# A change to a kernel

A Trainium2 kernel in raw Bass. Each change is traced through the code before it is run; then its result is given, and at the end why.

## The inputs

From the reference program:

~~~python
D_MODEL = 1024
BATCH = 1
SEQ = 512
DEPTH = 1
DEC_BATCH = 8
DEC_SEQ = 1
PAST_LEN = 4096
PAGE_SIZE = 128
D_A = D_MODEL
D_B = D_MODEL
D_C = D_MODEL
K_A = 3
K_B = 31
CHUNK = 128
C_GROUPS = 8
C_HEAD = D_C // C_GROUPS
N_BRANCH = 3
SPLIT_WIDTHS = (D_A, D_A, D_A, D_B, D_B, D_C, D_C, N_BRANCH * D_MODEL)
D_IN_TOTAL = 3 * D_A + 2 * D_B + 2 * D_C + N_BRANCH * D_MODEL
N_EXPERTS = 16
N_EXPERT_GROUPS = 4
EXPERTS_PER_GROUP = N_EXPERTS // N_EXPERT_GROUPS
TOP_K = 2
D_EXPERT = D_MODEL // 2
ALPHA = (2 * DEPTH) ** 0.25
BETA = (8 * DEPTH) ** -0.25
LN_EPS = 1e-5
kernel_name = 'parallel_conv_chunkmlp_moe_decode_step'
_drawn_inputs = setup_inputs
def setup_inputs(seed: int = 0) -> dict:
    key = jax.random.key(seed)
    ks = iter(jax.random.split(key, 40))
    f32 = jnp.float32
    def nrm(shape, scale):
        return jax.random.normal(next(ks), shape, f32) * scale
    return {
        'x_prompt': nrm((BATCH, SEQ, D_MODEL), 1.0),
        'x_sample': nrm((DEC_BATCH, DEC_SEQ, D_MODEL), 1.0),
        'state_conv_a': nrm((DEPTH, DEC_BATCH, K_A - 1, D_A), 1.0),
        'state_conv_b': nrm((DEPTH, DEC_BATCH, K_B - 1, D_B), 1.0),
        'w_in': nrm((DEPTH, D_MODEL, D_IN_TOTAL), D_MODEL ** -0.5),
        'conv_a_w': nrm((DEPTH, K_A, D_A), K_A ** -0.5),
        'w_a_out': nrm((DEPTH, D_A, D_MODEL), BETA * D_A ** -0.5),
        'conv_b_w': nrm((DEPTH, K_B, D_B), K_B ** -0.5),
        'conv_b_bias': nrm((DEPTH, D_B), 0.02),
        'norm_b_g': 1.0 + nrm((DEPTH, D_B), 0.1),
        'norm_b_b': nrm((DEPTH, D_B), 0.02),
        'w_b_out': nrm((DEPTH, D_B, D_MODEL), BETA * D_B ** -0.5),
        'v_norm_g': 1.0 + nrm((DEPTH, D_C), 0.1),
        'v_norm_b': nrm((DEPTH, D_C), 0.02),
        'w_spatial': nrm((DEPTH, C_GROUPS, CHUNK, CHUNK), CHUNK ** -0.5),
        'b_spatial': 1.0 + nrm((DEPTH, C_GROUPS, CHUNK), 0.1),
        'w_c_out': nrm((DEPTH, D_C, D_MODEL), BETA * D_C ** -0.5),
        'w_o': nrm((DEPTH, D_MODEL, D_MODEL), BETA * D_MODEL ** -0.5),
        'ln1_g': 1.0 + nrm((DEPTH, D_MODEL), 0.1),
        'ln1_b': nrm((DEPTH, D_MODEL), 0.02),
        'router_w': nrm((D_MODEL, N_EXPERTS), D_MODEL ** -0.5),
        'router_b': nrm((N_EXPERTS,), 0.01),
        'expert_w_gate': nrm((DEPTH, N_EXPERTS, D_MODEL, D_EXPERT), D_MODEL ** -0.5),
        'expert_w_up': nrm((DEPTH, N_EXPERTS, D_MODEL, D_EXPERT), D_MODEL ** -0.5),
        'expert_w_down': nrm((DEPTH, N_EXPERTS, D_EXPERT, D_MODEL), BETA * D_EXPERT ** -0.5),
        'ln2_g': 1.0 + nrm((DEPTH, D_MODEL), 0.1),
        'ln2_b': nrm((DEPTH, D_MODEL), 0.02),
    }
def setup_inputs(seed=0):
    import zlib
    import numpy as np
    out = dict(_drawn_inputs(seed))
    spreads = {}
    factors = {'norm_b_b': 8.0, 'v_norm_b': 2.778, 'ln2_b': 2.816, 'conv_b_bias': 3.829}
    for name, (base, spread) in spreads.items():
        noise = np.random.default_rng([zlib.crc32(name.encode()), seed]).standard_normal(out[name].shape)
        drawn = base * np.exp(spread * noise) if base else spread * noise
        out[name] = __import__('jax').numpy.asarray(drawn.astype(out[name].dtype))
    for name, factor in factors.items():
        out[name] = (out[name] * factor).astype(out[name].dtype)
    return out
~~~

## The kernel

This version passes the check below. Parts that the changes do not touch are left out, as marked.

~~~python
from contextlib import ExitStack
import concourse.bass as bass
from concourse import mybir
F32 = mybir.dt.float32
F32R = mybir.dt.float32r
BF16 = mybir.dt.bfloat16
I32 = mybir.dt.int32
ALU = mybir.AluOpType
ACT = mybir.ActivationFunctionType
AX = mybir.AxisListType
P = 128
D = 1024
KB = D // P
TP, TS = 512, 8
T = TP + TS
HALF = T // 2
NTB = 5
KA, KC = 3, 31
E, EF = 16, 512
FB = EF // P
GROUPS, PER_GROUP = 4, 4
CH = 4
CW = D * FB // CH
BY_POOL = {"gate": (), "up": (), "down": ()}
N_RING = 6
RING_AT = {"gate": (0, 1, 2, 3), "up": (4, 5, 0, 1), "down": (2, 3, 4, 5), "last": (0, 1, 2, 3)}
C = 96
PASSES = -(-T // C)
TURN = [PER_GROUP * (t % GROUPS) + t // GROUPS for t in range(E)]
EARLY = E - GROUPS
ALPHA = 2.0 ** 0.25
EPS = 1e-5
A_BG, A_CG, A_H, B_VAL, B_GATE, C_U, C_V, G_A, G_B, G_C = (D * i for i in range(10))
R_CONVB, R_CONVA, R_BIAS, R_NBG, R_NBB, R_VG, R_VB, R_L1G, R_L1B, R_STA = 0, 31, 34, 35, 36, 37, 38, 39, 40, 41
NROWS = R_STA + 2 * TS
N_S1 = 0
N_GA = N_S1 + 6 * KB
N_U = N_GA + 2 * KB
N_GC = N_U + KB
N_GB = N_GC + 2 * KB
N_WO = N_GB + 2 * KB
N_END = N_WO + KB
ROUNDS = [("rows", 1), ("sb0", 0), ("sb1", 1), ("ws0", 0), ("ws1", 1),
# ... lines 44 to 48 left out
DONE = {name: i + 1 for i, (name, _) in enumerate(ROUNDS)}
TILE = dict(ROUNDS)
BEFORE = {name: next((n for n, t in reversed(ROUNDS[:i]) if t == tile), None) for i, (name, tile) in enumerate(ROUNDS)}
class Tally:
    def __init__(self, eng, sem, start=0):
        self.eng, self.sem, self.base, self.n, self.var = eng, sem, start, 0, None
    def inc(self, ins):
        ins.then_inc(self.sem, 1)
        self.n += 1
    def value(self, lag=0):
        now = self.base + self.n - lag
        return now if self.var is None else self.var + now
    def wait(self, lag=0):
        self.eng.wait_ge(self.sem, self.value(lag))
    def enter(self, i, per):
        self.outer, self.per, self.var, self.n0 = self.n, per, i * per, self.n
    def leave(self, count):
        assert self.n - self.n0 == self.per, (self.n - self.n0, self.per)
        self.var, self.n = None, self.n0 + self.per * count
def rep(ap, axis, n):
    v = ap.unsqueeze(axis)
    shape = list(v.shape)
    shape[axis] = n
    return v.to_broadcast(shape)
def build(nc, x_prompt, x_sample, state_conv_a, state_conv_b, w_in, conv_a_w, w_a_out, conv_b_w, conv_b_bias,
# ... lines 74 to 76 left out
    h_rows = nc.dram_tensor("h_rows", (T, D), F32, kind="Internal").ap()
    y_rows = nc.dram_tensor("y_rows", (PASSES * E * C, D), F32, kind="Internal").ap()
# ... lines 79 to 86 left out
    with ExitStack() as ctx:
        U = KB * T * 4
# ... lines 89 to 91 left out
        def region(name, size):
            at[name] = cursor[0]
            cursor[0] += (size + 31) // 32 * 32
# ... lines 95 to 97 left out
        def place(name, where, shape, dt=F32, plus=0):
            return nc.alloc_sbuf_tensor_at(name, shape, dt, offset=at[where] + plus)
        def sb(name, shape, dt=F32):
            size = 1
            for n in shape[1:]:
                size *= n
            region(name, size * (2 if dt == BF16 else 4))
            return place(name, name, shape, dt)
        def sem(name):
            return ctx.enter_context(nc.semaphore(name))
# ... lines 108 to 127 left out
        WB = KB * EF * 4
# ... lines 129 to 134 left out
        ring = place("ring", "RING", [P, N_RING, CW], F32R)
        y_a = place("y_a", "X_HI", [P, NTB, D])
        h_back = place("h_back", "X_HI", [P, NTB, D], plus=NTB * D * 4)
        y_b = place("y_b", "Q_HI", [P, NTB, D])
        ln2_rows = place("ln2_rows", "Q_HI", [P, 2, D], plus=NTB * D * 4)
        ev = [sb(f"ev{i}", [P, T]) for i in range(5)]
# ... lines 141 to 187 left out
        stats = sb("stats", [P, 2, 2, 6])
        agg = sb("agg", [P, 2, 4])
        assert cursor[0] <= nc.sbuf_usable_end - 64, (cursor[0], nc.sbuf_usable_end)
        pr = [ctx.enter_context(nc.psum_tensor(f"pr{i}", [P, 2, 512], F32)) for i in range(2)]
        work = [ctx.enter_context(nc.psum_tensor(f"work{i}", [P, 2, 512], F32)) for i in range(2)]
# ... lines 193 to 235 left out
        MATRICES = ("gate", "up", "down")
        class Pass:
            def __init__(self, tag):
                self.onehot_ready, self.ids_mm, self.ids_ready = sem(tag + "onehot"), sem(tag + "ids_mm"), sem(tag + "ids_ready")
                self.gathered = sem(tag + "gathered")
                self.turned, self.hs_hi_ready, self.hs_lo_ready = sem(tag + "turned"), sem(tag + "hs_hi"), sem(tag + "hs_lo")
                self.landed = {k: [sem(tag + f"{k}_in{i}") for i in range(3)] for k in MATRICES}
                self.hi = {k: sem(tag + f"{k}_hi") for k in MATRICES}
                self.lo_dve = {k: sem(tag + f"{k}_lo_dve") for k in MATRICES}
                self.lo_pool = {k: sem(tag + f"{k}_lo_pool") for k in MATRICES}
                self.done = {k: sem(tag + f"{k}_done") for k in MATRICES}
                self.silu_ready, self.u_ready, self.y_ready = sem(tag + "silu"), sem(tag + "u"), sem(tag + "y_ready")
                self.u_turned, self.u_hi_ready, self.u_lo_ready = sem(tag + "u_turned"), sem(tag + "u_hi"), sem(tag + "u_lo")
                self.stored = sem(tag + "stored")
        first, further = Pass("first_"), Pass("more_")
        block = ctx.enter_context(nc.Block())
        READ = {"rows": (setup_done, 1), "sb0": (setup_done, 2), "sb1": (setup_done, 3),
# ... lines 253 to 258 left out
        def work_wait(eng, name):
            if BEFORE[name]:
                eng.wait_ge(*READ[BEFORE[name]])
        def further_passes(eng):
            eng.wait_ge(count_ready, 1)
            return eng.value_load(count_i[0:1, 0:1], min_val=0, max_val=T)
        def each_tile(eng, step):
            step(0, 0, 0, lambda d: TURN[d])
            with eng.Fori(0, 2) as i:
                for m in range(1, 7):
                    step(i * 6 + m, m, i * 2, lambda d: i * (TURN[m + d + 6] - TURN[m + d]) + TURN[m + d])
            for e in (13, 14, 15):
                step(e, e, 0, lambda d: TURN[e + d])
        x_tile = (pr[0], pr[1], work[0], work[1])
        def chunk(kind, slot, i, of=w_e):
            return of[kind][slot][:, i * CW:(i + 1) * CW]
        def rounded(kind, i, last=False):
            return ring[:, RING_AT["last" if last else kind][i]]
        def before_chunk(ps, kind, i, t, last=False):
            if last:
                return (ps.done["up"], t * CH + CH) if i < 2 else (ps.done["down"], t * CH + i - 1)
            if kind == "gate":
                return (ps.done["up"], (t - 1) * CH + i + 3) if i < 2 else (ps.done["down"], (t - 1) * CH + i - 1)
            if kind == "up":
                return (ps.done["down"], (t - 1) * CH + i + 3) if i < 2 else (ps.done["gate"], t * CH + i - 1)
            return (ps.done["gate"], (t + 1) * CH + i + 3) if i < 2 else (ps.done["up"], (t + 1) * CH + i - 1)
        @block.sync
        def _(sp):
            sp.dma_start(xs_tok[:], x_sample[:, 0, :]).then_inc(xs_in, 16)
            for b in range(4):
                sp.dma_start(x_tok[:, b, :], x_prompt[0, b * P:(b + 1) * P, :]).then_inc(x_in[b], 16)
            def load(slot, n, view, col):
                sp.wait_ge(w_split, n * 2 + 2)
                sp.sem_inc(loads_begun, 1)
                sp.dma_start(raw[:, slot], view[:, :, bass.ds(col, P)]).then_inc(raw_in[slot], 16)
            s1_roles = (B_GATE, B_VAL, C_V, A_CG, A_H, A_BG)
            for r in range(2):
# ... lines 296 to 306 left out
            def pairs(n0, gate, out_v):
                with sp.Fori(0, KB) as o:
                    load(0, o * 2 + n0, in_v, o * P + gate)
                    load(1, o * 2 + (n0 + 1), out_v, o * P)
            def singles(n0, view, col0):
                with sp.Fori(0, KB // 2) as i:
                    for s in range(2):
                        load(s, i * 2 + (n0 + s), view, i * 2 * P + (col0 + s * P))
# ... lines 315 to 321 left out
            def expert_load(ps, s, x, kind):
                view, k = views[kind]
                sp.dma_start(w_e[kind][s][:].rearrange("p (k n) -> p k n", k=k), view[:, bass.ds(x * k, k), :]).then_inc(ps.landed[kind][s], 16)
            def reload(ps, s, x, kind, t):
                sp.wait_ge(ps.done[kind], t * CH + (2 * CH if kind == "down" else CH))
                expert_load(ps, s, x, kind)
            def store(ps, e, t, row0):
                sp.wait_ge(ps.y_ready, t + 2)
                sp.dma_start(y_rows[bass.ds(e * C + row0, C), :], y_out[:]).then_inc(ps.stored, 16)
            def load_back():
                sp.dma_start(h_back[:, 0:4, :], h_rows[0:TP, :].rearrange("(b p) n -> p b n", p=P)).then_inc(back_in, 16)
                sp.dma_start(h_back[0:TS, 4, :], h_rows[TP:T, :]).then_inc(back_in, 16)
            def load_rows():
                sp.dma_start(ln2_rows[:, 0, :], ln2_g[0].partition_broadcast(P)).then_inc(back_in, 16)
                sp.dma_start(ln2_rows[:, 1, :], ln2_b[0].partition_broadcast(P)).then_inc(back_in, 16)
            def expert_pass(ps, row0, n0):
                def step(e, m, i2, expert):
                    if m <= 12:
                        reload(ps, m % 3, expert(3), "gate", e + n0)
                        reload(ps, m % 3, expert(3), "up", e + n0)
                    if m == E - 1 and ps is first:
                        sp.wait_ge(ps.done["down"], (E - 1) * CH)
                        load_back()
                    if m:
                        if m <= 13:
                            reload(ps, (m - 1) % 3, expert(2), "down", e + n0 - 1)
                        store(ps, e - 1, e + n0 - 1, row0)
                each_tile(sp, step)
            def h_out():
                for b in range(NTB):
                    n = P if b < 4 else TS
                    sp.wait_ge(h_tok_ready, b + 1)
                    sp.dma_start(h_rows[b * P:b * P + n, :], h_tok[b][:]).then_inc(h_stored, 16)
            early = [(e, kind) for e in (0, 1) for kind in MATRICES][:4]
            for i in range(KB):
                load(i % 2, N_WO + i, o_v, i * P)
                if i % 2 and i // 2 < len(early):
                    e, kind = early[i // 2]
                    if i == 1:
                        sp.wait_ge(proj_done, 2 + N_WO)
                    if e == 1:
                        sp.wait_ge(gated, 28 + 3 * KB + KB - 1)
                    expert_load(first, e, TURN[e], kind)
            expert_load(first, 1, TURN[1], "up")
            sp.wait_ge(proj_done, 2 + N_END)
            expert_load(first, 2, TURN[2], "gate")
            expert_load(first, 2, TURN[2], "up")
            expert_load(first, 1, TURN[1], "down")
            h_out()
            expert_load(first, 2, TURN[2], "down")
            sp.sem_inc(first.stored, 16)
            expert_pass(first, 0, 0)
            load_rows()
            n_max = further_passes(sp)
            with sp.If(n_max > C):
                store(first, E - 1, E - 1, 0)
                sp.wait_ge(first.stored, 16 * (E + 1))
                sp.wait_ge(back_in, 64)
                for b in range(NTB):
                    sp.wait_ge(y_a_in[b], 16)
                sp.sem_inc(further.stored, 16)
                with sp.Fori(0, PASSES - 1) as q:
                    for s in range(3):
                        for which in MATRICES:
                            expert_load(further, s, TURN[s], which)
                    expert_pass(further, q * (E * C) + E * C, q * E)
                    store(further, E - 1, q * E + (E - 1), q * (E * C) + E * C)
                sp.wait_ge(further.stored, 16 * (E * (PASSES - 1) + 1))
                load_back()
                load_rows()
            with sp.Else():
                store(first, E - 1, E - 1, 0)
                sp.wait_ge(first.stored, 16 * (E + 1))
                sp.nop()
            sp.sem_inc(y_read, 1)
            for b in range(NTB):
                n = P if b < 4 else TS
                sp.wait_ge(fin_ready, b + 1)
                dst = y_prompt[0, b * P:(b + 1) * P, :] if b < 4 else y_sample[:, 0, :]
                sp.dma_start(dst, y_a[0:n, b, :]).then_inc(fin_out[b % 2], 16)
            sp.wait_ge(fin_out[0], 48)
            sp.wait_ge(fin_out[1], 32)
            sp.wait_ge(tails_out, 80)
            sp.wait_ge(states_out, 32)
        @block.gpsimd
        def _(pool):
            chain = Tally(pool, pool_chain)
            pool.sem_inc(w_split, 4)
            chain.inc(pool.memset(ident[:], 0.0))
            chain.wait()
            pool.affine_select(out=ident[:], in_=ident[:], compare_op=ALU.not_equal, fill=1.0, base=0,
                               pattern=[[-1, P]], channel_multiplier=1).then_inc(const_ready, 1)
            pool.memset(mean_w[:], 1.0 / D)
            pool.memset(eps_t[:, 1:2], EPS / ALPHA ** 2)
            pool.memset(eps_t[:, 0:1], EPS).then_inc(const_ready, 1)
            def lower(slot, n):
                for h in range(2):
                    k = slice(h * KB // 2, (h + 1) * KB // 2)
                    pool.wait_ge(w_rounded, n * 2 + (h + 1))
                    pool.tensor_tensor(w_lo[:, slot, k], raw[:, slot, k], w_hi[:, slot, k].bitcast(F32), ALU.subtract).then_inc(w_split, 1)
            with pool.Fori(0, N_GA // 6) as j:
                for r in range(6):
                    lower(r % 2, j * 6 + r)
            pool.wait_ge(spatial_in, 48)
            pool.affine_select(out=ws_nat[:], in_=ws_nat[:], compare_op=ALU.is_ge, fill=0.0, base=0,
                               pattern=[[0, KB], [-1, P]], channel_multiplier=1).then_inc(spatial_masked, 1)
            chain.inc(pool.memset(tri[:], 1.0))
            pool.memset(ones_b[:], 1.0)
            chain.wait()
            pool.affine_select(out=tri[:], in_=tri[:], compare_op=ALU.is_ge, fill=0.0, base=-1,
                               pattern=[[1, P]], channel_multiplier=-1)
            pool.iota(id_cols[:, :, 0], pattern=[[P, NTB]], base=0, channel_multiplier=0, allow_small_or_imprecise_dtypes=True)
            pool.iota(id_cols[:, :, 1], pattern=[[0, NTB]], base=0, channel_multiplier=1, allow_small_or_imprecise_dtypes=True)
            pool.iota(e_off[:].rearrange("p b (g i) -> p b g i", i=PER_GROUP), pattern=[[0, NTB], [C, GROUPS], [GROUPS * C, PER_GROUP]], base=0, channel_multiplier=0, allow_small_or_imprecise_dtypes=True)
            pool.iota(c4[:].rearrange("p b (g i) -> p (b g) i", i=PER_GROUP), pattern=[[0, NTB * GROUPS], [-1, PER_GROUP]],
                      base=PER_GROUP, channel_multiplier=0, allow_small_or_imprecise_dtypes=True).then_inc(const_ready, 1)
            with pool.Fori(0, (N_END - N_GA) // 2) as j:
                for s in range(2):
                    lower(s, j * 2 + (N_GA + s))
            pool.wait_ge(gated, 28 + 4 * KB + KB - 1)
            pool.iota(iota, pattern=[[1, C]], base=0, channel_multiplier=0,
                      allow_small_or_imprecise_dtypes=True).then_inc(const_ready, 1)
            def gather(ps, m, t):
                pool.wait_ge(ps.ids_ready, t + 2)
                pool.wait_ge(ps.turned, t + 1)
                pool.sem_inc(gathers_begun, 1)
                pool.indirect_dma_start(out=hs[:], out_offset=None, in_=h_rows,
                                        in_offset=bass.IndirectOffsetOnAxis(ap=ids[:, m % 2:m % 2 + 1], axis=0)).then_inc(ps.gathered, 16)
            def low_parts(ps, kind, s, t, last=False):
                for i in BY_POOL[kind]:
                    pool.wait_ge(ps.hi[kind], t * CH + (i + 1))
                    pool.tensor_tensor(chunk(kind, s, i, w_e_lo), chunk(kind, s, i), rounded(kind, i, last).bitcast(F32),
                                       ALU.subtract).then_inc(ps.lo_pool[kind], 1)
            def expert_pass(ps, n0):
                gather(ps, 0, n0)
                if ps is further:
                    low_parts(ps, "gate", 0, n0)
                def step(e, m, i2, expert):
                    t = e + n0
                    if m == 0:
                        gather(ps, 1, t + 1)
                    low_parts(ps, "up", m % 3, t)
                    if m <= 13:
                        gather(ps, m, t + 2)
                    if m:
                        low_parts(ps, "down", (m - 1) % 3, t - 1)
                    if m < 15:
                        low_parts(ps, "gate", (m + 1) % 3, t + 1)
                each_tile(pool, step)
                low_parts(ps, "down", 0, n0 + (E - 1), last=True)
            low_parts(first, "gate", 0, 0)
            pool.wait_ge(h_stored, 16 * NTB)
            expert_pass(first, 0)
            def fetch(dst, slot, landed, table):
                for b in range(NTB):
                    n = P if b < 4 else TS
                    pool.indirect_dma_start(out=dst[0:n, b, :], out_offset=None, in_=table,
                                            in_offset=bass.IndirectOffsetOnAxis(ap=slot[0:n, b:b + 1], axis=0)).then_inc(landed[b], 16)
            pool.wait_ge(slots_ready, 3)
            pool.wait_ge(first.stored, 16 * (EARLY + 1))
            pool.wait_ge(first.done["down"], (E - 1) * CH)
            fetch(y_a, slot_early, y_a_in, y_rows[0:EARLY * C, :])
            n_max = further_passes(pool)
            with pool.If(n_max > C):
                with pool.Fori(0, PASSES - 1) as q:
                    expert_pass(further, q * E)
                pool.wait_ge(y_read, 1)
                fetch(y_a, slot_a, y_a_in, y_rows)
                fetch(y_b, slot_b, y_b_in, y_rows)
            with pool.Else():
                pool.wait_ge(y_read, 1)
                fetch(y_b, slot_b, y_b_in, y_rows[0:E * C, :])
        @block.scalar
        def _(act):
            act.sem_inc(evacuated, 2)
            def round_w(slot, use, n):
                act.wait_ge(raw_in[slot], use * 16 + 16)
                act.wait_ge(proj_done, n + 1)
                for h in range(2):
                    k = slice(h * KB // 2, (h + 1) * KB // 2)
                    act.activation(w_hi[:, slot, k], raw[:, slot, k], ACT.Copy).then_inc(w_rounded, 1)
            def evacuate(n, src, out, func=ACT.Copy):
                act.wait_ge(proj_done, n + 3)
                act.activation(out, src[:, :, 0:HALF], func).then_inc(evacuated, 1)
            def halves(ap):
                return ap.rearrange("p (h t) -> p h t", h=2)
            act.wait_ge(x_turned, 1)
            act.activation(x_hi[:, :, TP:T], pr[1][:, 0, 0:KB * TS].rearrange("p (k s) -> p k s", s=TS), ACT.Copy).then_inc(x_rounded, 1)
            for b in range(4):
                act.wait_ge(x_turned, b + 2)
                act.activation(x_hi[:, :, b * P:(b + 1) * P], x_tile[b][:].rearrange("p h (k t) -> p (h k) t", t=P), ACT.Copy).then_inc(x_rounded, 1)
            round_w(0, 0, 0)
            def next_w(s, use, n):
                round_w(1 - s, use if s == 0 else use + 1, n + 1)
            def late_load(r):
                if r == 1:
                    act.dma_start(ws_nat[:], w_spatial[0].rearrange("g t s -> t g s")).then_inc(spatial_in, 16)
                if r == 2:
                    act.dma_start(bs[:], b_spatial[0].partition_broadcast(P)).then_inc(spatial_in, 16)
                if r == 3:
                    with nc.allow_non_contiguous_dma(reason="one weight per group"):
                        act.dma_start(w00[:].unsqueeze(2), w_spatial[0, :, 0, 0:1].partition_broadcast(P)).then_inc(spatial_in, 16)
                if r == 4:
                    act.dma_start(rw[:], router_w.rearrange("(k p) e -> p k e", p=P)).then_inc(late_in, 16)
                if r == 5:
                    act.dma_start(rb[:], router_b.partition_broadcast(P)).then_inc(late_in, 16)
            def column_block(j, with_loads=False):
                for r, (out, func, g) in enumerate(((halves(ev[0][:]), ACT.Sigmoid, 1), (halves(ev[1][:]), ACT.Copy, 1),
                                                    (None, ACT.Copy, 0), (halves(ev[2][:]), ACT.Copy, 2),
                                                    (halves(ev[3][:]), ACT.Copy, 2), (halves(ev[4][:]), ACT.Copy, 3))):
                    n = j * 6 + r
                    next_w(r % 2, j * 3 + r // 2, n)
                    if with_loads:
                        late_load(r)
                    if out is None:
                        out = v[:, bass.ds(j, 1), :].rearrange("p o (h t) -> p (o h) t", h=2)
                    else:
                        act.wait_ge(gated, j * 3 + g)
                    evacuate(n, pr[r % 2], out, func)
            column_block(0, with_loads=True)
            with act.Fori(1, KB) as j:
                column_block(j)
            def gate_pairs(n0, m0, count, with_b=False):
                with act.Fori(0, count // 2) as i:
                    for b in range(2):
                        mm = i * 2 + (m0 + b)
                        for s in range(2):
                            n = i * 4 + (n0 + 2 * b + s)
                            next_w(s, i * 2 + (n0 // 2 + b), n)
                            if s == 0:
                                act.wait_ge(gated, mm + 26)
                            evacuate(n, pr[s], halves(ev[2 * b + s][:]), ACT.Copy if s else ACT.Sigmoid)
                        if with_b:
                            act.wait_ge(b_normed, i * 2 + (b + 1))
                            act.activation(sig_b[:, bass.ds(i * 2 + b, 1), :], cb[:, bass.ds(i * 2 + b, 1), :], ACT.Sigmoid).then_inc(b_sig, 1)
            def singles(n0, m0, count, last=False):
                with act.Fori(0, count // 2 - (1 if last else 0)) as i:
                    for s in range(2):
                        n = i * 2 + (n0 + s)
                        next_w(s, i + n0 // 2, n)
                        act.wait_ge(gated, i * 2 + (m0 + s + 26))
                        evacuate(n, pr[s], halves(ev[2 * s][:]))
                if last:
                    for s in range(2):
                        n = n0 + count - 2 + s
                        if s == 0:
                            next_w(s, n // 2, n)
                        act.wait_ge(gated, m0 + count - 2 + s + 26)
                        evacuate(n, pr[s], halves(ev[2 * s][:]))
            def root(name, k):
                act.wait_ge(round_done, DONE[name])
                if k:
                    act.wait_ge(std_used, k)
                act.activation(halves(std[:]), work[TILE[name]][:, :, 0:HALF], ACT.Sqrt, bias=eps_t[:, 0:1]).then_inc(std_ready, 1)
            gate_pairs(N_GA, 0, 4)
            gate_pairs(N_GA + 8, 4, 2)
            root("varV", 0)
            gate_pairs(N_GA + 12, 6, 2)
            root("varB", 1)
            for c in range(4):
                act.wait_ge(round_done, DONE[f"vt{c}"])
                act.activation(vt[:, c, :].rearrange("p (h t) -> p h t", h=2), work[TILE[f"vt{c}"]][:], ACT.Copy).then_inc(vt_ready, 1)
            for i, (name, k) in enumerate((("tailB", 38), ("tailA", 10), ("tailV", 8))):
                act.wait_ge(round_done, DONE[name])
                act.activation(tails[0:k, i, :].rearrange("p (h t) -> p h t", h=2), work[TILE[name]][0:k], ACT.Copy).then_inc(tails_ready, 1)
            act.wait_ge(tails_ready, 3)
            act.dma_start(new_b_prompt[0, 0], tails[0:30, 0, :]).then_inc(tails_out, 16)
            act.dma_start(new_b_sample[0, :, KC - 2, :], tails[30:38, 0, :]).then_inc(tails_out, 16)
            act.dma_start(new_a_prompt[0, 0], tails[0:2, 1, :]).then_inc(tails_out, 16)
            act.dma_start(new_a_sample[0, :, KA - 2, :], tails[2:10, 1, :]).then_inc(tails_out, 16)
            act.dma_start(new_v_sample[0, :, 0, :], tails[0:8, 2, :]).then_inc(tails_out, 16)
            singles(N_U, 8, 8)
            gate_pairs(N_GC, 16, 8, with_b=True)
            gate_pairs(N_GB, 24, 8)
            singles(N_WO, 32, 8, last=True)
            def rounded_parts(ps, kind, s, use, t, free=(), last=False, chunks=range(CH)):
                act.wait_ge(ps.landed[kind][s], use * 16 + 16)
                for i in chunks:
                    if i not in free:
                        act.wait_ge(*before_chunk(ps, kind, i, t, last))
                    act.activation(rounded(kind, i, last), chunk(kind, s, i), ACT.Copy).then_inc(ps.hi[kind], 1)
            for k in range(KB):
                act.wait_ge(h_centred, k + 1)
                act.activation(sq_h[:, k, :], m[:, k, :], ACT.Square).then_inc(sq_h_ready, 1)
            root("varH", 2)
            rounded_parts(first, "gate", 0, 0, 0, free=range(CH))
            for k in range(KB):
                act.wait_ge(h_white, k + 1)
                act.activation(m[:, k, :], m[:, k, :], ACT.Identity, scale=par[:, k * NROWS + R_L1G:k * NROWS + R_L1G + 1],
                               bias=par[:, k * NROWS + R_L1B:k * NROWS + R_L1B + 1]).then_inc(h_ready, 1)
            act.wait_ge(lg_turned, 1)
            act.activation(lg[0:E, :].rearrange("p (h t) -> p h t", h=2), work[TILE["logits"]][0:E, :, 0:HALF], ACT.Copy).then_inc(lg_ready, 1)
            act.wait_ge(logits_ready, 1)
            act.activation(probs[:], probs[:], ACT.Exp).then_inc(exp_ready, 1)
            for b in range(NTB):
                n = P if b < 4 else TS
                act.wait_ge(round_done, DONE[f"ht{b}"])
                act.activation(h_tok[b][:].rearrange("p (h t) -> p h t", h=2), work[TILE[f"ht{b}"]][0:n], ACT.Copy).then_inc(h_tok_ready, 1)
            def u_in_last(ps, t):
                act.wait_ge(ps.u_turned, t + 1)
                act.activation(u_hi_last[:].rearrange("p f t -> p (f t)"), pr[1][:, 0, 0:FB * C], ACT.Copy).then_inc(ps.u_hi_ready, 1)
            def tokens_in(ps, m, t):
                act.wait_ge(ps.turned, t + 2)
                act.activation(hs_hi[:, m % 2].rearrange("p (h k) t -> p h (k t)", h=2), work[0][:, :, 0:KB // 2 * C], ACT.Copy).then_inc(ps.hs_hi_ready, 1)
            def u_in(ps, t):
                act.wait_ge(ps.u_turned, t + 1)
                act.activation(u_hi[:].rearrange("p f t -> p (f t)"), pr[1][:, 0, 0:FB * C], ACT.Copy).then_inc(ps.u_hi_ready, 1)
            def rows_out(ps, t, src=work[1]):
                act.wait_ge(ps.done["down"], t * CH + 2 * CH)
                act.wait_ge(ps.stored, t * 16 + 16)
                act.activation(y_out[:].rearrange("p (h n) -> p h n", h=2), src[0:C], ACT.Copy).then_inc(ps.y_ready, 1)
            def gate_silu(ps, t):
                act.wait_ge(ps.done["gate"], t * CH + CH)
                act.wait_ge(ps.u_ready, t + 1)
                act.activation(silu[:], pr[0][0:C, 0, :], ACT.Silu).then_inc(ps.silu_ready, 1)
# ... lines 637 to 640 left out
                def step(e, m, i2, expert):
                    t, s, last_s, next_s = e + n0, m % 3, (m - 1) % 3, (m + 1) % 3
                    if m == 0:
                        tokens_in(ps, 0, t)
                    rounded_parts(ps, "up", s, i2 + m // 3 + uses[s], t, free=() if m else (0, 1))
                    use = i2 + (m - 1) // 3 + uses[last_s]
                    if m:
                        rounded_parts(ps, "down", last_s, use, t - 1, chunks=(0, 1))
                    gate_silu(ps, t)
                    if m:
                        u_in(ps, t - 1)
                    if m < 15:
                        tokens_in(ps, m + 1, t + 1)
                    if m:
                        rounded_parts(ps, "down", last_s, use, t - 1, chunks=(2, 3))
                    if m < 15:
                        rounded_parts(ps, "gate", next_s, i2 + (m + 1) // 3 + uses[next_s], t + 1)
                    if 0 < m < E - 1:
                        rows_out(ps, t - 1)
# ... lines 660 to 679 left out
            for b in range(NTB):
                n = P if b < 4 else TS
                s = b % 2
                act.wait_ge(var_ready, b + 1)
                act.activation(agg[0:n, s, 2:3], agg[0:n, s, 1:2], ACT.Sqrt, bias=eps_t[0:n, 1:2]).then_inc(std2_ready, 1)
        @block.tensor
        def _(pe):
# ... lines 687 to 714 left out
            def setup_spatial():
                pe.wait_ge(spatial_masked, 1)
                pe.wait_ge(conv_done, KB)
                for i in range(2):
                    work_wait(pe, f"ws{i}")
                    for g in range(4):
                        mm = pe.transpose(work[TILE[f"ws{i}"]][:, 0, g * P:(g + 1) * P], ws_nat[:, 4 * i + g, :], ident[:])
                    mm.then_inc(round_done, 1)
            def project(slot, n, hi, lo):
                pe.wait_ge(evacuated, n + 1)
                for k in range(KB):
                    if k % (KB // 2) == 0:
                        pe.wait_ge(w_split, n * 2 + (5 + k // (KB // 2)))
                    for w, x in ((w_hi, hi), (w_hi, lo), (w_lo, hi)):
                        for h in range(2):
                            mm = pe.matmul(pr[slot][:, h, 0:HALF], w[:, slot, k, :], x[:, k, h * HALF:(h + 1) * HALF],
                                           start=(k == 0 and w is w_hi and x is hi), stop=(k == KB - 1 and w is w_lo))
                mm.then_inc(proj_done, 1)
            def mean(name, z):
                work_wait(pe, name)
                for h in range(2):
                    mm = pe.matmul(work[TILE[name]][:, h, 0:HALF], mean_w[:], z[:, h * HALF:(h + 1) * HALF], start=True, stop=True)
                mm.then_inc(round_done, 1)
# ... lines 738 to 744 left out
            def pairs(n0, count, hi, lo, ready):
                with pe.Fori(0, count) as o:
                    project(0, o * 2 + n0, x_hi, x_lo)
                    pe.wait_ge(ready, KB)
                    project(1, o * 2 + (n0 + 1), hi, lo)
            def singles(n0, hi, lo):
                with pe.Fori(0, KB // 2) as i:
                    for s in range(2):
                        project(s, i * 2 + (n0 + s), hi, lo)
# ... lines 754 to 830 left out
            def find_ids(ps, t):
                pe.wait_ge(ps.onehot_ready, t + 1)
                pe.wait_ge(ps.ids_ready, t + 1)
                for b in range(NTB):
                    mm = pe.matmul(pr[1][0:C, 1, 0:2], onehot[:, b, :], id_cols[:, b, :], start=(b == 0), stop=(b == NTB - 1))
                mm.then_inc(ps.ids_mm, 1)
            def turn(ps, t):
                pe.wait_ge(ps.gathered, t * 16 + 16)
                for k in range(KB):
                    mm = pe.transpose(work[0][:, k // 4, k % 4 * C:(k % 4 + 1) * C], hs[:, k * P:(k + 1) * P], ident[0:C, 0:C])
                mm.then_inc(ps.turned, 1)
# ... lines 842 to 856 left out
            def down(ps, s, t, chunks=range(CH)):
                if 0 in chunks:
                    pe.wait_ge(ps.u_lo_ready, t + 1)
                    pe.wait_ge(ps.y_ready, t + 1)
                product(ps, "down", s, t, u_hi, u_lo, lambda h: work[1][0:C, h, :], 2, chunks=chunks)
            def down_last(ps, t):
                pe.wait_ge(ps.u_lo_ready, t + 1)
                product(ps, "down", 0, t, u_hi_last, u_lo_last, lambda h: work[0][0:C, h, :], 2, last=True)
            def turn_u(ps, t):
                pe.wait_ge(ps.u_ready, t + 2)
                for f in range(FB):
                    mm = pe.transpose(pr[1][:, 0, f * C:(f + 1) * C], u[:, f * P:(f + 1) * P], ident[0:C, 0:C])
                mm.then_inc(ps.u_turned, 1)
# ... lines 870 to 873 left out
                def step(e, m, i2, expert):
                    t, s = e + n0, m % 3
                    x_hi_t, x_lo_t = hs_hi[:, m % 2], hs_lo[:, m % 2]
                    pe.wait_ge(ps.hs_lo_ready, t + 1)
                    pe.wait_ge(ps.silu_ready, t + 1)
                    product(ps, "gate", s, t, x_hi_t, x_lo_t, lambda h: pr[0][0:C, 0, :], 1)
                    if m <= 13:
                        find_ids(ps, t + 2)
                    if m:
                        turn_u(ps, t - 1)
                    if m < 15:
                        turn(ps, t + 1)
                    product(ps, "up", s, t, x_hi_t, x_lo_t, lambda h: pr[0][0:C, 1, :], 1)
                    if 0 < m < E - 1:
                        down(ps, (m - 1) % 3, t - 1)
# ... lines 889 to 911 left out
        def _(dve):
            chain = Tally(dve, dve_chain)
            last = [chain]
            def do(ins, tally=chain):
                tally.inc(ins)
                last[0] = tally
            def settle():
                last[0].wait()
# ... lines 920 to 923 left out
            def to(s):
                return tallies[s]
            to_logits, to_mb, to_count, to_slots = (Tally(dve, s) for s in (logits_ready, mb_ready, count_ready, slots_ready))
            to_var, to_fin = (Tally(dve, s) for s in (var_ready, fin_ready))
            def col(k, r):
                return par[:, bass.ds(k * NROWS + r, 1)]
            def blk(t, k, a=0, b=T):
                return t[:, bass.ds(k, 1), a:b].rearrange("p o t -> p (o t)")
            do(dve.memset(b_pad[:, 0:KC - 1], 0.0))
            do(dve.memset(a_pad[:, 0:KA - 1], 0.0))
# ... lines 934 to 1004 left out
            def centre(name, z):
                dve.wait_ge(round_done, DONE[name])
                for h in range(2):
                    part = z[:, :, h * HALF:(h + 1) * HALF]
                    do(dve.tensor_tensor(part, part, rep(work[TILE[name]][:, h, 0:HALF], 1, KB), ALU.subtract),
                       to(centred) if h else chain)
            def squares(z, out):
                settle()
                do(dve.tensor_tensor(out[:], z[:], z[:], ALU.mult))
            def sum_blocks(z, out):
                settle()
                do(dve.tensor_reduce(out[:], z[:].rearrange("p k t -> p t k"), AX.X, ALU.add), to(summed))
            def whiten(z, k):
                dve.wait_ge(std_ready, k)
                settle()
                do(dve.reciprocal(std[:], std[:]))
                settle()
                do(dve.tensor_tensor(z[:], z[:], rep(std[:], 1, KB), ALU.mult), to(std_used))
                settle()
            def affine(z, k, g, b, tally):
                do(dve.tensor_scalar(z[:, k, :], z[:, k, :], col(k, g), col(k, b), ALU.mult, ALU.add), tally)
# ... lines 1026 to 1041 left out
            def split(z, hi, lo, tally):
                do(dve.tensor_copy(hi, z))
                settle()
                do(dve.tensor_tensor(lo, z, hi.bitcast(F32), ALU.subtract), tally)
# ... lines 1046 to 1128 left out
            def step(ins, tally=chain):
                do(ins, tally)
                settle()
# ... lines 1132 to 1142 left out
            def first_of(values, top, is_first, best, n):
                step(dve.tensor_reduce(top, values, AX.X, ALU.max))
                step(dve.tensor_tensor(is_first, values, rep(top, 2, n), ALU.is_equal))
                step(dve.tensor_tensor(is_first, is_first, grp(c4)[:, 0:is_first.shape[1], :], ALU.mult))
                step(dve.tensor_reduce(best, is_first, AX.X, ALU.max))
                step(dve.tensor_tensor(is_first, is_first, rep(best, 2, n), ALU.is_equal))
            dve.wait_ge(const_ready, 3)
            first_of(grp(probs), flat(g_m1), grp(oh1), flat(g_t), PER_GROUP)
            step(dve.scalar_tensor_tensor(probs[:], oh1[:], -2.0, probs[:], ALU.mult, ALU.add))
            first_of(grp(probs), flat(g_m2), grp(oh2), flat(g_t), PER_GROUP)
            step(dve.tensor_tensor(g_t[:], g_m1[:], g_m2[:], ALU.add))
            first_of(g_t[:], s_max[:], g_best[:], s_t[:], GROUPS)
            for t in (oh1, oh2):
                do(dve.tensor_tensor(grp(t), grp(t), over4(g_best), ALU.mult))
            settle()
            do(dve.tensor_tensor(mb[:, 0:4, :], oh1[:, 0:4, :], oh2[:, 0:4, :], ALU.add))
            do(dve.tensor_tensor(mb[0:TS, 4, :], oh1[0:TS, 4, :], oh2[0:TS, 4, :], ALU.add), to_mb)
            do(dve.tensor_tensor(g_m1[:], g_m1[:], g_best[:], ALU.mult))
            step(dve.tensor_tensor(g_m2[:], g_m2[:], g_best[:], ALU.mult))
            do(dve.tensor_reduce(s_w1[:], g_m1[:], AX.X, ALU.add))
            step(dve.tensor_reduce(s_w2[:], g_m2[:], AX.X, ALU.add))
            step(dve.tensor_tensor(s_sum[:], s_w1[:], s_w2[:], ALU.add))
            step(dve.reciprocal(s_sum[:], s_sum[:]))
            step(dve.tensor_scalar(s_sum[:], s_sum[:], 1.0 / ALPHA, None, ALU.mult))
            do(dve.tensor_tensor(s_w1[:], s_w1[:], s_sum[:], ALU.mult))
            step(dve.tensor_tensor(s_w2[:], s_w2[:], s_sum[:], ALU.mult))
            pos = t1
            dve.wait_ge(round_done, DONE["pos"])
            do(dve.tensor_copy(pos[:], work[0][:, 0, 0:NTB * E].rearrange("p (b e) -> p b e", e=E)))
            step(dve.tensor_reduce(s_ps[:, 0:1], work[0][:, 0, NTB * E:(NTB + 1) * E], AX.X, ALU.max))
            do(dve.tensor_copy(count_i[:], s_ps[:, 0:1]), to_count)
            step(dve.tensor_tensor(posm[:], pos[:], mb[:], ALU.mult))
            step(dve.scalar_tensor_tensor(posm[:], mb[:], -1.0, posm[:], ALU.add, ALU.add))
            def mark(ps, x):
                dve.tensor_tensor(onehot[:], rep(iota, 1, NTB), posm[:, :, bass.ds(x, 1)].to_broadcast([P, NTB, C]),
                                  ALU.is_equal).then_inc(ps.onehot_ready, 1)
            def take_ids(ps, m, t):
                dve.wait_ge(ps.ids_mm, t + 1)
                with nc.allow_low_precision(reason="whole numbers"):
                    dve.tensor_reduce(ids[:, m % 2:m % 2 + 1], pr[1][0:C, 1, 0:2], AX.X, ALU.add).then_inc(ps.ids_ready, 1)
            def low_parts(ps, kind, s, t, chunks=range(CH), last=False):
                for i in chunks:
                    if i not in BY_POOL[kind]:
                        dve.wait_ge(ps.hi[kind], t * CH + (i + 1))
                        dve.tensor_tensor(chunk(kind, s, i, w_e_lo), chunk(kind, s, i), rounded(kind, i, last).bitcast(F32),
                                          ALU.subtract).then_inc(ps.lo_dve[kind], 1)
            def tokens_low(ps, m, t):
                dve.wait_ge(ps.hs_hi_ready, t + 1)
                part = lambda x: x[:, m % 2].rearrange("p (h k) t -> p h (k t)", h=2)
                dve.tensor_tensor(part(hs_lo), work[0][:, :, 0:KB // 2 * C], part(hs_hi).bitcast(F32), ALU.subtract).then_inc(ps.hs_lo_ready, 1)
            def gated_product(ps, t):
                dve.wait_ge(ps.silu_ready, t + 2)
                dve.wait_ge(ps.done["up"], t * CH + CH)
                dve.tensor_tensor(u[:], silu[:], pr[0][0:C, 1, :], ALU.mult).then_inc(ps.u_ready, 1)
            def u_low_last(ps, t):
                dve.wait_ge(ps.u_hi_ready, t + 1)
                dve.tensor_tensor(u_lo_last[:].rearrange("p f t -> p (f t)"), pr[1][:, 0, 0:FB * C],
                                  u_hi_last[:].rearrange("p f t -> p (f t)").bitcast(F32), ALU.subtract).then_inc(ps.u_lo_ready, 1)
            def u_low(ps, t):
                dve.wait_ge(ps.u_hi_ready, t + 1)
                dve.tensor_tensor(u_lo[:].rearrange("p f t -> p (f t)"), pr[1][:, 0, 0:FB * C],
                                  u_hi[:].rearrange("p f t -> p (f t)").bitcast(F32), ALU.subtract).then_inc(ps.u_lo_ready, 1)
            def expert_pass(ps, n0):
                mark(ps, TURN[0])
                take_ids(ps, 0, n0)
                mark(ps, TURN[1])
                low_parts(ps, "gate", 0, n0)
                take_ids(ps, 1, n0 + 1)
                def step(e, m, i2, expert):
                    t, s, last_s = e + n0, m % 3, (m - 1) % 3
                    if m == 0:
                        tokens_low(ps, 0, t)
                    low_parts(ps, "up", s, t, (0, 1))
                    if ps is first and m == E - 1:
                        order_slots()
                    if m <= 13:
                        mark(ps, expert(2))
                    low_parts(ps, "up", s, t, (2, 3))
                    if m:
                        low_parts(ps, "down", last_s, t - 1, (0, 1))
                    if m <= 13:
                        take_ids(ps, m, t + 2)
                    if m:
                        u_low(ps, t - 1)
                    if m < 15:
                        tokens_low(ps, m + 1, t + 1)
                    if m:
                        low_parts(ps, "down", last_s, t - 1, (2, 3))
                    if m < 15:
                        low_parts(ps, "gate", (m + 1) % 3, t + 1, (0, 1))
                    gated_product(ps, t)
                    if m < 15:
                        low_parts(ps, "gate", (m + 1) % 3, t + 1, (2, 3))
                    if ps is first and m == 13:
                        find_slots(oh1, s_slot)
                    if ps is first and m == 14:
                        find_slots(oh2, s_slot2)
                each_tile(dve, step)
                t = n0 + (E - 1)
                low_parts(ps, "down", 0, t, (0, 1), last=True)
                u_low_last(ps, t)
                low_parts(ps, "down", 0, t, (2, 3), last=True)
            s_wa, s_wb = s_max, s_sum
            def find_slots(oh, out):
                do(dve.tensor_tensor(t2[:], oh[:], e_off[:], ALU.mult))
                do(dve.tensor_tensor(probs[:], oh[:], pos[:], ALU.mult))
                settle()
                do(dve.tensor_reduce(out[:], t2[:], AX.X, ALU.add))
                step(dve.tensor_reduce(s_ps[:], probs[:], AX.X, ALU.add))
                step(dve.tensor_tensor(out[:], out[:], s_ps[:], ALU.add))
                for k in range(1, PASSES):
                    step(dve.tensor_scalar(s_t[:], s_ps[:], float(k * C), float(E * C - C), ALU.is_ge, ALU.mult))
                    step(dve.tensor_tensor(out[:], out[:], s_t[:], ALU.add))
            def order_slots():
                step(dve.tensor_tensor(s_t[:], s_slot[:], s_slot2[:], ALU.is_gt))
                do(dve.tensor_tensor(s_wa[:], s_w2[:], s_t[:], ALU.mult))
                do(dve.tensor_tensor(s_wb[:], s_w1[:], s_t[:], ALU.mult))
                step(dve.tensor_scalar(s_t[:], s_t[:], -1.0, 1.0, ALU.mult, ALU.add))
                do(dve.tensor_tensor(s_w1[:], s_w1[:], s_t[:], ALU.mult))
                step(dve.tensor_tensor(s_w2[:], s_w2[:], s_t[:], ALU.mult))
                do(dve.tensor_tensor(s_wa[:], s_wa[:], s_w1[:], ALU.add))
                do(dve.tensor_tensor(s_wb[:], s_wb[:], s_w2[:], ALU.add))
                do(dve.tensor_tensor(s_t[:], s_slot[:], s_slot2[:], ALU.min))
                step(dve.tensor_tensor(s_ps[:], s_slot[:], s_slot2[:], ALU.max))
                do(dve.tensor_copy(slot_a[:], s_t[:]), to_slots)
                do(dve.tensor_copy(slot_b[:], s_ps[:]), to_slots)
                step(dve.tensor_scalar(s_t[:], s_t[:], float(EARLY * C - 1), None, ALU.min))
                step(dve.tensor_copy(slot_early[:], s_t[:]), to_slots)
            def partials(landed):
                last[0] = chain
                for b in range(NTB):
                    n = P if b < 4 else TS
                    dve.wait_ge(y_a_in[b], landed)
                    a = y_a[0:n, b, :]
                    dve.scalar_tensor_tensor(a, a, s_wa[0:n, b:b + 1], h_back[0:n, b, :], ALU.mult, ALU.add).then_inc(partial_ready, 1)
            dve.sem_inc(first.ids_ready, 1)
            dve.sem_inc(first.u_ready, 1)
            dve.wait_ge(const_ready, 4)
            expert_pass(first, 0)
            n_max = further_passes(dve)
            with dve.If(n_max > C):
                dve.sem_inc(further.ids_ready, 1)
                dve.sem_inc(further.u_ready, 1)
                dve.wait_ge(first.y_ready, E + 1)
                with dve.Fori(0, PASSES - 1) as q:
                    dve.tensor_scalar(posm[:], posm[:], -float(C), None, ALU.add).then_inc(more_posm, 1)
                    dve.wait_ge(more_posm, q + 1)
                    expert_pass(further, q * E)
                dve.wait_ge(back_in, 128)
                partials(32)
            with dve.Else():
                dve.wait_ge(back_in, 64)
                partials(16)
            def summed_up(b):
                n, s = P if b < 4 else TS, b % 2
                dve.wait_ge(y_b_in[b], 16)
                dve.wait_ge(partial_ready, NTB)
                step(dve.scalar_tensor_tensor(y_a[0:n, b, :], y_b[0:n, b, :], s_wb[0:n, b:b + 1], y_a[0:n, b, :], ALU.mult, ALU.add))
                for h in range(2):
                    do(dve.bn_stats(stats[0:n, s, h, :], y_a[0:n, b, h * 512:(h + 1) * 512]))
                settle()
                do(dve.bn_aggr(agg[0:n, s, 0:2], stats[0:n, s].rearrange("p h c -> p (h c)")), to_var)
            def normalise(b):
                n, s = P if b < 4 else TS, b % 2
                to_var.wait(0 if b == NTB - 1 else 1)
                do(dve.scalar_tensor_tensor(y_b[0:n, b, :], y_a[0:n, b, :], agg[0:n, s, 0:1], ln2_rows[0:n, 0, :], ALU.subtract, ALU.mult))
                dve.wait_ge(std2_ready, b + 1)
                do(dve.reciprocal(agg[0:n, s, 2:3], agg[0:n, s, 2:3]))
                settle()
                do(dve.scalar_tensor_tensor(y_a[0:n, b, :], y_b[0:n, b, :], agg[0:n, s, 2:3], ln2_rows[0:n, 1, :], ALU.mult, ALU.add), to_fin)
            last[0] = chain
            summed_up(0)
            for b in range(1, NTB):
                summed_up(b)
                normalise(b - 1)
            normalise(NTB - 1)
_INS = ['x_prompt', 'x_sample', 'state_conv_a', 'state_conv_b', 'w_in', 'conv_a_w', 'w_a_out', 'conv_b_w', 'conv_b_bias',
        'norm_b_g', 'norm_b_b', 'w_b_out', 'v_norm_g', 'v_norm_b', 'w_spatial', 'b_spatial', 'w_c_out', 'w_o', 'ln1_g', 'ln1_b',
        'router_w', 'router_b', 'expert_w_gate', 'expert_w_up', 'expert_w_down', 'ln2_g', 'ln2_b']
_OUTS = [(1, 512, 1024), (8, 1, 1024), (1, 1, 2, 1024), (1, 1, 30, 1024), (1, 8, 2, 1024), (1, 8, 30, 1024), (1, 8, 1, 1024)]
def kernel(**inputs):
    import numpy as _np
    import concourse.bacc as _bacc
    from concourse import mybir as _mybir
    from concourse.bass_utils import run_bass_kernel_spmd as _run
    nc = _bacc.Bacc("TRN2", target_bir_lowering=False, num_devices=1)
    arrays, args = {}, []
    for name in _INS:
        a = _np.ascontiguousarray(inputs[name])
        arrays[f"in_{name}_dram"] = a
        args.append(nc.dram_tensor(f"in_{name}_dram", a.shape, _mybir.dt.from_np(a.dtype), kind="ExternalInput").ap())
    for i, shape in enumerate(_OUTS):
        args.append(nc.dram_tensor(f"out_{i}_dram", shape, _mybir.dt.float32, kind="ExternalOutput").ap())
    build(nc, *args)
    r = _run(nc, [arrays], core_ids=[0])
    return tuple(r.results[0][f"out_{i}_dram"] for i in range(len(_OUTS)))
~~~

## The check

Each version is built for the chip and then run in the instruction-level simulator with its race detector on. The run must end, and the outputs must be finite and agree with the reference within bounds. A version can fail by a data race, a semaphore race, a deadlock, NaN or inf, wrong values, a read of memory that it has not written, or a refusal by the build. The simulator fills memory that was never written with NaN and refuses most reads of bytes that still belong to an earlier tile.

## Change 1, to the kernel above

~~~diff
--- before.py
+++ after.py
@@ -476,7 +476,7 @@
                 for b in range(NTB):
                     n = P if b < 4 else TS
                     pool.indirect_dma_start(out=dst[0:n, b, :], out_offset=None, in_=table,
-                                            in_offset=bass.IndirectOffsetOnAxis(ap=slot[0:n, b:b + 1], axis=0)).then_inc(landed[b], 16)
+                                            in_offset=bass.IndirectOffsetOnAxis(ap=slot[0:n, b:b + 1], axis=0), compute_op=ALU.add).then_inc(landed[b], 16)
             pool.wait_ge(slots_ready, 3)
             pool.wait_ge(first.stored, 16 * (EARLY + 1))
             pool.wait_ge(first.done["down"], (E - 1) * CH)
~~~

### Trace

1. The diff has one hunk. In `fetch`, the `pool.indirect_dma_start` gains `compute_op=ALU.add`. It touches the destinations `y_a` (region X_HI) and `y_b` (region Q_HI), `[P, NTB, D]` F32 each, the tables `y_rows[...]`, the slot tiles and the semaphores `y_a_in[b]`, `y_b_in[b]`. Shapes, counts and increments are unchanged. `fetch` is called for `y_a` early, and later either for `y_b` alone or for `y_a` and `y_b`.

2. Is the operand legal? The DMA is issued from `pool`, so it is SWDGE. The Trainium skill (DMA: Bandwidth & Descriptors) ties per-element accumulate during DMA to SWDGE and describes CCE ADD in the data path. Source and destination are both F32, so no cast arises. An accumulating gather into SBUF is not excluded there. Whether the builder accepts it with these arguments is not shown by any line; nothing printed refuses it.

3. What does the DMA now do? Before: `y_a[n, b, :] = table[slot]`. Now: `y_a[n, b, :] += table[slot]`. The same skill page says that an accumulate reads its destination and writes it later. So the prior bytes of `y_a` and `y_b` enter the result.

4. Who writes `y_a` before the first fetch? `y_a = place("y_a", "X_HI", [P, NTB, D])` lies over the region named X_HI, first used by an `x_hi`-like tile: `act.activation(x_hi[:, :, TP:T], ...)` and the four block writes. No printed line clears `y_a` with a memset. Pool's memsets are `ident`, `mean_w`, `eps_t`, `tri`, `ones_b`; the printed DVE ones are `b_pad`, `a_pad`. Some lines are left out (141 to 187, 934 to 1004, 1046 to 1128), so a clear there is not excluded by sight, but the passing code overwrote these bytes fully and had no need of one.

5. Are the prior bytes written at all? `y_a` has 5 * 1024 * 4 = 20480 bytes per partition. `x_hi` has KB * T = 8 * 520 = 4160 elements of 4 bytes, 16640 bytes, the value of `U`. So `y_a` covers all of `x_hi`, if that sits at the start of X_HI, and 3840 bytes beyond. `h_back` follows at plus 20480 and ends at 40960 bytes, so several earlier regions are overlaid. The placements of those regions are in omitted lines, as is what is stored there.

6. Could those bytes be unwritten, giving NaN? The overlay spans regions holding transformed activations of the first stage, such as `x_hi` and probably its low part. Block 4 fetches only `y_a[0:TS, 4, :]`, bytes 16384 to 20480 on 8 partitions. The bytes 16384 to 16640 are the end of `x_hi`; the rest belong to the neighbour. If that neighbour was used, the values are finite. `Q_HI` likewise appears to hold a full-size high part. Raw allocations at offsets carry no tile ownership, so stale bytes are plain readable bytes. No printed line shows an unwritten hole.

7. What value results? `x_hi` holds rounded inputs of scale 1. For block 0, `y_a` becomes expert output plus a rounded `x` value in an unrelated layout. Then `partials` takes `a * s_wa + h_back`, and `summed_up` adds `y_b * s_wb`. `s_wa` and `s_wb` are routing weights that sum to 1/ALPHA, about 0.84. Each error is of the order of 0.4 before the layer norm, whose input has scale of order 1. The norm does not remove it, since it varies along D. Outputs `y_prompt` and `y_sample` are therefore wrong by far more than rounding.

8. Does the branch `n_max > C` add more? There `fetch(y_a, slot_a, y_a_in, y_rows)` runs again on a `y_a` already holding the early rows. Under add these accumulate on top of them, a further error for tokens with both fetches. The page's warning about repeated indices concerns scatter destinations; here the repeated indices are on the source, which may repeat.

9. Does the added read of the destination race? In the early fetch, the last accesses to the old X_HI data are projections and roundings long before; `pool.wait_ge(slots_ready, 3)`, `first.stored` and `first.done["down"]` precede the fetch. The former write already needed order after old readers. The new read needs order after old writers. Those writers were read by PE matmuls that waited for them, and PE's later increments feed `done["down"]`, so the order carries over. For `y_a` again: SP waits for `y_a_in[b]` at 16 before `further.stored`, and `pool.wait_ge(y_read, 1)` follows. Each block has its own bytes and semaphore. No new race is visible.

10. Deadlock: increments stay 16 per block and every wait is unchanged.

11. Forecast: the certain fault is that stale activations are added into `y_a` and `y_b`, giving finite wrong outputs. NaN or a refused read would need an unwritten overlay byte, and a build refusal would need a rule not shown; both are less likely.

Verdict before the run: it gives wrong values (chance of passing: 3 in 100).

### Result

The version read memory that it had not written, or went out of bounds.

~~~text
RuntimeError: Attempt to read data for sbuf tensor y_a_91 (id: 48) accessed memory that's potentially conflicting with
  - w_gate_lo1_82 (line 99, 
~~~

## Trying a fix

The message refuses a read of `y_a_91`, id 48, because its bytes may still belong to `w_gate_lo_82`; the text is cut after "line 99,". Under `compute_op=ALU.add`, the first `fetch(y_a, ...)` reads its destination. `y_a` lies in X_HI, likely shared with the gate weights' low parts, and no printed line writes it first, so the old tile's bytes are an addend. The old fetch only wrote. `y_b` in Q_HI has the same slip, and the second `y_a` fetch would add onto leftovers of the further passes. A repair that keeps the accumulate has to write zeros under the fetch's own waits and let the DMA wait for them. Doing so inside `fetch` covers all three calls. `chain` counts at build time, so the `Else` branch must resume from the count before the `If`.

~~~diff
--- before.py
+++ after.py
@@ -476,4 +476,8 @@
                 for b in range(NTB):
                     n = P if b < 4 else TS
+                    chain.inc(pool.memset(dst[0:n, b, :], 0.0))
+                chain.wait()
+                for b in range(NTB):
+                    n = P if b < 4 else TS
                     pool.indirect_dma_start(out=dst[0:n, b, :], out_offset=None, in_=table,
                                             in_offset=bass.IndirectOffsetOnAxis(ap=slot[0:n, b:b + 1], axis=0), compute_op=ALU.add).then_inc(landed[b], 16)
@@ -483,4 +487,5 @@
             fetch(y_a, slot_early, y_a_in, y_rows[0:EARLY * C, :])
             n_max = further_passes(pool)
+            cleared = chain.n
             with pool.If(n_max > C):
                 with pool.Fori(0, PASSES - 1) as q:
@@ -491,4 +496,5 @@
             with pool.Else():
                 pool.wait_ge(y_read, 1)
+                chain.n = cleared
                 fetch(y_b, slot_b, y_b_in, y_rows[0:E * C, :])
         @block.scalar
~~~

Each accumulate now reads zeros in exactly the rows it names, so the sum equals the gathered row. The memsets stand behind the waits that already guarded the writes. `pool_chain` goes from 2 to 7, then to 12 in `Else`, or 12 and 17 in `If`, so each wait can be met. No space is added. The remaining risk is how the simulator treats an accumulating gather, and whether a left-out line uses `pool_chain`. Chance of passing: 87 in 100.

The patched version passed the check.

The run confirms that zeroing under the name of `y_a` and `y_b` satisfies the check; the patched version was not run on a chip. It cures the fault and keeps the accumulate. Each `fetch` now holds its first gather until all five clears end. Each gather now adds its rows to zeros, so the result is that of the plain gather before the change. The run took one side of `n_max > C`, so the other count is unproven. The message names `y_a` alone; that `y_b` would have been refused as well follows from the same code but was not run, and what Q_HI held before stands in left-out lines. "covers all three calls" is false: four are printed. The message names `w_gate_lo1_82`, not `w_gate_lo_82`.

## Why change 1 failed

The deciding rule is the check's own: it refuses most reads of bytes that still belong to an earlier tile, and this read is one of them. Before the change each gather overwrote its rows before `partials` or `summed_up` read them, so what lay there never mattered.

A chip has no owner check and would add the leftover bytes. Over the gate low parts these are rounding residues of weights and may be tiny. The tensors under the rest of `y_a` and under `y_b` are not printed, so the size of the harm is open (not run).

The trace in hindsight. Step 6 went wrong: "Raw allocations at offsets carry no tile ownership, so stale bytes are plain readable bytes." That was assumed. The check states that it refuses most reads of bytes that still belong to an earlier tile, and `place` gives each overlay its own named tensor. Steps 3 and 4 had already found the read and no printed clear, so the refusal followed before any value could be compared.

Steps 6 and 7 took `x_hi` as the contents at the time of the fetch, and step 7 derived an error near 0.4 from it. The message names a gate low-part tile, so that figure has no basis. Step 9 placed the last old accesses "long before", at projections and roundings. The gate low parts are written during the expert pass: slot 1 last serves m = 13, since 13 % 3 = 1. Step 8 took the early rows to be still in `y_a` at the second fetch. The further passes write the gate low parts again, so where these overlap `y_a` the early rows are gone.

Step 11 called the adding of stale activations "the certain fault", which rests on the same assumption about the contents. It ranked the refused read below wrong values for want of "an unwritten overlay byte"; bytes written under another name suffice. Steps 2 and 10 hold: the patched version keeps the accumulate, builds and ends.

To carry over. When a DMA gains an accumulate, treat its destination as an operand that is read. Find a write of the intended addend under that same tensor name, and a wait that lets it finish before the DMA is issued. On reused SBUF such a write is easily missing. Bytes written under the former name do not satisfy this checker.
